# A change to a kernel

A Trainium2 kernel in raw Bass. Each change is traced through the code before it is run; then its result is given, and at the end why.

## The inputs

From the reference program:

~~~python
D_MODEL = 1024
BATCH = 1
SEQ = 256
DEPTH = 2
GRID_W = 64
Q_BLOCK = 128
HEAD_DIM = 64
ROPE_THETA = 10000.0
EPS = 1e-6
NEG_INF = -1e30
A_HEADS = 8
A_KV_HEADS = 2
B_HEADS = 8
B_BRANCHES = ((128, 1), (512, 4), (2048, 16))
NUM_BUCKETS = 32
REL_MAX_DISTANCE = 1024
C_HEADS = 16
C_Q_RANK = 256
C_KV_RANK = 128
C_NOPE_DIM = 64
C_ROPE_DIM = 32
C_V_DIM = 64
D_FF = 4 * D_MODEL
A_Q_W = A_HEADS * HEAD_DIM
A_KV_W = A_KV_HEADS * HEAD_DIM
B_W = B_HEADS * HEAD_DIM
AB_IN_W = A_Q_W + 2 * A_KV_W + 3 * B_W
AB_OUT_IN = A_Q_W + B_W
C_DOWN_W = C_Q_RANK + C_KV_RANK + C_ROPE_DIM
C_QK_DIM = C_NOPE_DIM + C_ROPE_DIM
C_OUT_IN = C_HEADS * C_V_DIM
N_EVEN = (DEPTH + 1) // 2
N_ODD = DEPTH // 2
N_EVEN_2 = (DEPTH + 1) // 2
N_ODD_2 = DEPTH // 2
MIX_WIDTH = D_MODEL
HALF = MIX_WIDTH // 2
ML_HEADS = 4
ML_HD = HALF // ML_HEADS
ML_CHUNK = 64
FOX_HEADS = 8
FOX_HD = HALF // FOX_HEADS
FOX_QBLOCK = 128
SSM_HEADDIM = 64
SSM_HEADS = HALF // SSM_HEADDIM
SSM_GROUPS = 2
SSM_CONV = 4
def setup_inputs(seed=0):
    out = dict(first_inputs(seed))
    for name, value in second_inputs(seed + 1).items():
        if name != "x":
            out[name + "_2"] = value
    return out
def setup_inputs(seed=0):
    import zlib
    import numpy as np
    out = dict(_drawn_inputs(seed))
    spreads = {}
    factors = {'norm_mix_g': 7.033,
     'a_q_norm_g': 8.0,
     'a_k_norm_g': 8.0,
     'c_q_norm_g': 8.0,
     'c_kv_norm_g': 8.0,
     'ev_ml_norm_2': 8.0,
     'od_conv_b_2': 8.0,
     'od_d_skip_2': 8.0,
     'od_ssm_norm_2': 8.0,
     'od_pool_b_2': 8.0,
     'od_pool_scale_2': 3.003,
     'ffn_conv_b_2': 6.512}
    for name, (base, spread) in spreads.items():
        noise = np.random.default_rng([zlib.crc32(name.encode()), seed]).standard_normal(out[name].shape)
        drawn = base * np.exp(spread * noise) if base else spread * noise
        out[name] = __import__('jax').numpy.asarray(drawn.astype(out[name].dtype))
    for name, factor in factors.items():
        out[name] = (out[name] * factor).astype(out[name].dtype)
    return out
~~~

## The kernel

This version passes the check below. Parts that the changes do not touch are left out, as marked.

~~~python
import math
from contextlib import ExitStack
import numpy as np
import concourse.bass as bass
import concourse.mybir as mybir
F32 = mybir.dt.float32
F32R = mybir.dt.float32r
ACT = mybir.ActivationFunctionType
ALU = mybir.AluOpType
AX = mybir.AxisListType
P = 128
T = 256
TT = T // P
# ... lines 14 to 19 left out
RMS_EPS, LN_EPS = 1e-6, 1e-5
ALPHA = 4.0 ** 0.25
RAW, CUT = 3, 4
AHEAD = 3
CW = 2048
# ... lines 25 to 31 stand in the diff
START, _n = {}, 0
for _name, _k in STREAM:
    START[_name] = _n
    _n += _k
CHUNKS = _n
PARTS = [("mix_g", 16), ("mlp_g", 16), ("final_g", 8), ("aq_g", 1), ("aq_gs", 1), ("ak_g", 1), ("ak_gs", 1),
# ... lines 38 to 45 left out
NPAR = _n
# ... lines 47 to 53 left out
def build(nc, x, stream, params, consts, onehot, logc, relb, evb_row, ln_rows, pool_w, pool_mat, vec_row, vec_scratch, out):
    with ExitStack() as ctx:
# ... lines 56 to 58 left out
        def S(name):
            if name not in sems:
                sems[name] = ctx.enter_context(nc.semaphore(name))
            return sems[name]
        bank = [ctx.enter_context(nc.psum_tensor(f"bank{b}", [P, 512], F32)) for b in range(8)]
        raw = sb("raw", [P, RAW, CW])
        w_hi = sb("w_hi", [P, CUT, 8, 256], F32R)
        w_lo = sb("w_lo", [P, CUT, 8, 256], F32R)
        xs = sb("xs", [P, DT, 2, T], F32R)
        xs_hi, xs_lo = xs[:, :, 0, :], xs[:, :, 1, :]
        h = sb("h", [P, DT, T])
        par = sb("par", [P, NPAR])
# ... lines 71 to 75 left out
        tb = sb("tb", [P, 2, 512])
# ... lines 77 to 92 left out
        sq = carve(2048, "p (k t) -> p k t", t=T)
        yb = carve(2048, "p (k t) -> p k t", t=T)
        prob = carve(1024, "p (b n) -> p b n", b=2)
        probT = carve(1024, "p (b n) -> p b n", b=2)
        prob3 = [prob[:, 0, :], prob[:, 1, :], tb[:, 0, :]]
        prob4 = [prob[:, 0, :], prob[:, 1, :], tb[:, 0, :], tb[:, 1, :]]
        r_q, eps_col = small[:, 24:40], small[:, 16:18]
        mixer = used[0]
        qa = carve(1536, "p (k t) -> p k t", t=T)
        qb = carve(2048, "p (k t) -> p k t", t=T)
# ... lines 103 to 109 stand in the diff
        vc = carve(2048, "p (s n) -> p s n", s=TT)
        used[0] = mixer
        ef = carve(5120, "p (k t) -> p k t", t=T)
        ve = carve(2048, "p (s n) -> p s n", s=TT)
        evb = yb.rearrange("p k t -> p (k t)")[:, 0:1024]
# ... lines 115 to 138 left out
        r_bc, eps_s, r_col = rstd[:, :], mu[:, :], small[:, 60:62]
# ... lines 140 to 152 left out
        def pc(name, i=0, rows=P):
            return par[0:rows, COL[name] + i:COL[name] + i + 1]
        def cc(name, n, rows=P):
            return con[0:rows, CC[name]:CC[name] + n]
        eye, ones = cc("eye", 128), cc("ones", 128)
        def over(ap, n, where=1):
            if where == 1:
                return ap.unsqueeze(1).to_broadcast([ap.shape[0], n, ap.shape[1]])
            return ap.unsqueeze(2).to_broadcast([ap.shape[0], ap.shape[1], n])
# ... lines 162 to 170 left out
        fills = [0] * 8
# ... lines 172 to 174 left out
        made = {}
        def claim(pe, key):
            while turn[0] % 8 >= rotating[0]:
                turn[0] += 1
            b = turn[0] % 8
            turn[0] += 1
            return claim_bank(pe, key, b)
        def claim_bank(pe, key, b):
            if fills[b]:
                pe.wait_ge(S(f"bank{b}_drained"), fills[b])
# ... lines 185 to 188 left out
        def filled(ins, key):
            b = made[key][0]
            fcount[b] += 1
            ins.then_inc(S(f"bank{b}_filled"), 1)
            made[key][2:] = [f"bank{b}_filled", fcount[b]]
        def filled_by_chunk(key, c):
            made[key][2:] = ["chunk_used", c + 1]
        def full(eng, key):
            b, _, s, n = made[key]
            eng.wait_ge(S(s), n)
            return bank[b]
        def drained(ins, key):
            return ins.then_inc(S(f"bank{made[key][0]}_drained"), 1)
# ... lines 202 to 207 stand in the diff
            mm = nc.tensor.matmul
            def chunk(c):
                pe.wait_ge(S("w_lo_ready"), c + 1)
                return w_hi[:, c % CUT], w_lo[:, c % CUT]
            def used_up(ins):
                ins.then_inc(S("chunk_used"), 1)
            def three(out, lh, ll, rh, rl, start, stop):
                mm(out, lh, rh, start=start, stop=False, skip_group_check=True)
                mm(out, lh, rl, start=False, stop=False, skip_group_check=True)
                return mm(out, ll, rh, start=False, stop=stop, skip_group_check=True)
            def dense(name, rows, first=0, tiles=2, wait=None, pairs=False, tiles_in=tuple(range(8)), between=lambda i: None,
                      after=lambda i: None, src=(xs_hi, xs_lo)):
                for i in range(first, rows):
                    c = START[name] + i
                    hi, lo = chunk(c)
                    o = claim(pe, (name, i))
                    nt = tiles if i == rows - 1 else 2
                    stepwise = i == 0 and wait is not None
                    order = [(j, k) for k in tiles_in for j in range(nt)] if stepwise else \
                        [(j, k) for j in range(nt) for k in range(8)]
                    for j, k in order:
                        if not stepwise and (j, k) == (1, 0):
                            between(i)
                        if stepwise and pairs and j == 0 and k % 2 == 0:
                            pe.wait_ge(S("xs_ready"), XS[wait] - 3 + tiles_in.index(k) // 2)
                        if stepwise and not pairs and j == 0:
                            pe.wait_ge(S("xs_ready"), XS[wait] - 7 + tiles_in.index(k))
                        s = slice(j * P, (j + 1) * P)
                        last = three(o[:, j * T:(j + 1) * T], hi[:, k, s], lo[:, k, s], src[0][:, k, :],
                                     src[1][:, k, :], start=(k == tiles_in[0] and not j) if stepwise else k == 0, stop=(k == 7))
                    used_up(last)
                    filled_by_chunk((name, i), c)
                    after(i)
            def dense_beside(name, rows, first=0, wait=None, tiles_in=tuple(range(8))):
                for i in range(first, rows):
                    c = START[name] + i
                    hi, lo = chunk(c)
                    o = [claim(pe, (name, i)), claim(pe, (name, i, "second"))]
                    stepwise = i == 0 and wait is not None
                    order = [(j, k) for k in tiles_in for j in range(2)] if stepwise else [(j, k) for j in range(2) for k in range(8)]
                    for j, k in order:
                        if stepwise and j == 0 and k % 2 == 0:
                            pe.wait_ge(S("xs_ready"), XS[wait] - 3 + tiles_in.index(k) // 2)
                        s = slice(j * P, (j + 1) * P)
                        mm(o[j][:, :], hi[:, k, s], xs[:, k, :, :].rearrange("p a t -> p (a t)"), start=(k == tiles_in[0]), stop=False,
                           skip_group_check=True)
# ... lines 254 to 259 left out
            def half_piece(name, part, j, src):
                c = START[name] + 2 * part + j // 4
                hi, lo = half_views(c)
                key = (name, part, j // 2)
# ... lines 264 to 275 left out
            def last_half(name, i, src, wait, sums=lambda: None):
                c = START[name] + 2
                hi, lo = half_views(c)
# ... lines 279 to 287 left out
                hi, lo = half_views(c + 1)
# ... lines 289 to 314 left out
            def down_by_tokens(name, kt, ready, i):
                chunks, o = 2 * kt // 4, {}
                for c in range(chunks):
                    hi, lo = half_views(START[name] + c)
                    steps = [(u, t) for u in range(4) for t in range(TT)] if c < chunks - 1 else \
                        [(u, t) for t in range(TT) for u in range(4)]
                    for u, t in steps:
                        n, k = divmod(4 * c + u, kt)
                        key = (name, 2 * n + t)
# ... lines 324 to 334 left out
            def token_major(name, blocks, wait):
                for n in range(blocks):
                    o = [claim(pe, (name, n, t)) for t in range(TT)]
                    for kb in range(2):
                        c = START[name] + 2 * n + kb
                        hi, lo = chunk(c)
                        hi = hi.rearrange("p a b -> p (a b)").rearrange("p (k n) -> p k n", k=4)
                        lo = lo.rearrange("p a b -> p (a b)").rearrange("p (k n) -> p k n", k=4)
# ... lines 343 to 350 left out
            def down(name, kt, ready, per, after):
                for c in range(kt * 4 // 8):
                    hi, lo = chunk(START[name] + c)
                    for u in range(8 * c, 8 * c + 8):
                        n, k = divmod(u, kt)
                        if n == 0 and k % per == 0:
                            pe.wait_ge(S("hidden_ready"), ready + k // per + 1)
# ... lines 358 to 369 left out
            def token_sums(i):
                o = claim(pe, ("ssq", i))
                pe.wait_ge(S("squares_summed"), i + 1)
                for j in range(2):
                    last = mm(o[:, 0:T], ones, squares[:, j * T:(j + 1) * T], start=(j == 0), stop=(j == 1))
                if i in (0, 2, 4):
                    for t in range(TT):
                        for j in range(2):
                            last = mm(o[:, T + t:T + t + 1], squares[:, j * T + t * P:j * T + (t + 1) * P], ones[:, 0:1],
                                      start=(j == 0), stop=(j == 1))
                filled(last, ("ssq", i))
            def project(name, wait):
                dense(name, 4, wait=wait, src=(xo_hi, xo_lo))
# ... lines 383 to 425 stand in the diff
                o = claim(pe, ("vb", n)) if t == 0 else bank[made[("vb", n)][0]]
                s = slice(t * P, (t + 1) * P)
                for k in range(8):
                    last = three(o[:, t * T:(t + 1) * T], xs_hi[:, k, s], xs_lo[:, k, s], hi[:, k, :], lo[:, k, :],
                                 start=(k == 0), stop=(k == 7))
# ... lines 431 to 437 stand in the diff
            def b_tile(n, j):
                c = START["b_qk"] + n if n < 3 else START["b_qk3"]
                hi, lo = chunk(c)
                o = claim(pe, ("b_qk", n)) if j == 0 else bank[made[("b_qk", n)][0]]
                s = slice(j * P, (j + 1) * P)
                for k in range(8):
                    last = three(o[:, j * T:(j + 1) * T], hi[:, k, s], lo[:, k, s], xs_hi[:, k, :], xs_lo[:, k, :],
# ... lines 445 to 448 left out
            def first_half(name, m, wait):
                c = START[name] + m // 2
                hi, lo = (x.rearrange("p a b -> p (a b)").rearrange("p (j k n) -> p j k n", j=4, k=4) for x in chunk(c))
                if m == 0:
                    pe.wait_ge(S("xs_ready"), XS[wait] - 4)
# ... lines 454 to 464 left out
            def second_half(name, k, wait, tiles):
                c = START[name] + 2 + (k - 4) // 2
                hi, lo = (x.rearrange("p a b -> p (a b)").rearrange("p (k j n) -> p k j n", k=2, j=8) for x in chunk(c))
                pe.wait_ge(S("xs_ready"), XS[wait] - 7 + k)
# ... lines 469 to 481 left out
            def pair_scores(name, p, q, k, gate=None):
                o = [claim(pe, (name, "S", 2 * p + e)) for e in range(2)]
                last = [None, None]
                for t in range(TT):
                    for e in range(2):
                        i = 2 * p + e
                        last[e] = mm(o[e][:, t * T:(t + 1) * T], q(i)[:, t * P:(t + 1) * P], k(i), start=gate is None or t == 0,
                                     stop=gate is None, skip_group_check=gate is not None)
                if gate:
                    for t in range(TT):
                        for e in range(2):
                            row, rows = gate(2 * p + e)
                            last[e] = mm(o[e][:, t * T:(t + 1) * T], row, rows, start=False, stop=(t == 1), skip_group_check=True)
                for e in range(2):
                    filled(last[e], (name, "S", 2 * p + e))
# ... lines 497 to 505 left out
            def pair_values(name, p, base, v, probT=probT):
                for e in range(2):
                    evacuated(pe, (name, "T", 2 * p + e))
                o = claim(pe, (name, "O", p))
                for s in range(TT):
                    for e in range(2):
                        last = mm(o[64 * e:64 * e + 64, 0:T], v(2 * p + e, s), probT[:, e, s * T:(s + 1) * T],
                                  start=(s == 0), stop=(s == 1))
                last.then_inc(S("pair_pv"), 1)
                made[(name, "O", p)][2:] = ["pair_pv", base // 2 + p + 1]
            def ab_step(p):
                if p < 4:
                    pe.wait_ge(S("qa_ready"), p // 2 + 1)
                    pe.wait_ge(S("ka_ready"), 1)
# ... lines 520 to 526 stand in the diff
                    b_tile(0, 0)
                elif p < 4:
                    b_tile(p - 1, 1)
                elif p == 4:
                    v_tile(1, 1)
# ... lines 532 to 549 left out
                elif p == 8:
                    second_half("ab_out", 6, "ab", range(4))
                if p == 1:
                    evacuated(pe, "va")
                elif p in (5, 7):
                    evacuated(pe, ("vb", (p - 5) // 2))
# ... lines 556 to 562 stand in the diff
                    second_half("ab_out", 7, "ab", range(8))
            for p in range(9):
                ab_step(p)
            def opened(name, wait, banks, sums):
                for i in range(4):
# ... lines 568 to 570 left out
                    hi, lo = (x.rearrange("p a b -> p (a b)").rearrange("p (k j n) -> p k j n", k=2, j=8) for x in chunk(c))
                    pe.wait_ge(S("xs_ready"), XS[wait] - 3 + i)
# ... lines 573 to 588 left out
            dense("c_down", 3, tiles=1, wait="n2", pairs=True, between=lambda c: token_sums(2) if c == 1 else None)
# ... lines 590 to 599 left out
            def uq(n):
                c = START[f"c_uq{n // 4}"]
                hi, lo = (x.rearrange("p a b -> p (a b)").rearrange("p (k n) -> p k n", k=2) for x in chunk(c))
# ... lines 603 to 613 left out
            def kn(n):
                hi, lo = (x.rearrange("p a b -> p (a b)") for x in chunk(START["c_ukv"]))
# ... lines 616 to 621 left out
            def c_values(n):
                c = START["c_ukv"]
                hi, lo = (x.rearrange("p a b -> p (a b)") for x in chunk(c))
# ... lines 625 to 894 left out
        def _(act):
            af = nc.scalar.activation
            chain = [0]
            def link(ins):
                chain[0] += 1
                ins.then_inc(S("act_chain"), 1)
                act.wait_ge(S("act_chain"), chain[0])
            def cut(c):
                if c >= CHUNKS:
                    return
                act.wait_ge(S(f"raw{c % RAW}"), 16 * (c // RAW + 1))
                if c >= CUT:
                    act.wait_ge(S("chunk_used"), c - CUT + 1)
                af(w_hi[:, c % CUT].rearrange("p a b -> p (a b)"), raw[:, c % RAW, :], ACT.Copy)\
                    .then_inc(S("w_hi_ready"), 1)
# ... lines 910 to 918 left out
            def high_pair(n, src, g):
                for j in range(2):
                    ins = af(xs_hi[:, 2 * n + j, :], src[:, j * T:(j + 1) * T], ACT.Copy,
                             scale=pc(g[0], g[1] + 2 * n + j))
                ins.then_inc(S("xs_hi"), 1)
            def square_pair(n, src):
                af(sums[:, :] if n == 0 else squares, src, ACT.Square).then_inc(S("pair_squared"), 1)
# ... lines 926 to 965 left out
            def norm(i):
                g, b, p0 = ln_par(i)
                for t in range(TT):
# ... lines 969 to 974 left out
                    if i == 8:
                        key = last_piece(i, 0, t)
                        drained(af(token_half(0, t), by_tile(bank[made[key][0]][:, :]), ACT.Identity, **factor), key)
                        continue
                    key = last_piece(i, 1, t)
                    o = bank[made[key][0]]
                    for n in PAIRS if t == 0 else (0, 1):
                        src = token_pair(n, t) if n < 2 else by_tile(o[:, (n - 2) * T:(n - 1) * T])
# ... lines 983 to 987 left out
                def affine(n):
                    o = full(act, ("turn", i, n))
                    for j in range(2):
                        k = 2 * n + j
                        af(o[:, j * T:(j + 1) * T], o[:, j * T:(j + 1) * T], ACT.Identity, bias=pc(b, p0 + k),
                           scale=pc(g, p0 + k)).then_inc(S("affine_act"), 1)
# ... lines 994 to 1006 left out
            def mlp(name, opened=False):
                hb = HT[name]
                def high(i):
                    act.wait_ge(S("squared"), SQ[name] + i + 1)
                    af(hT_hi[:, 2 * i:2 * i + 2, :].rearrange("p a b -> p (a b)"), bank[made[(name, i)][0]][:, :],
                       ACT.Copy).then_inc(S("hidden_hi"), 1)
                for i in range(17):
                    if i >= 1:
                        high(i - 1)
                    if i < 16:
# ... lines 1017 to 1019 left out
                        if opened and i < 6:
# ... lines 1021 to 1023 left out
                            af(tb[:, i % 2, :], o[:, :], ACT.Relu).then_inc(S("relu"), 1)
                        else:
                            evacuated(act, (name, i, "second"))
                            af(o[:, :], tb[:, i % 2, :], ACT.Relu).then_inc(S("relu"), 1)
# ... lines 1028 to 1030 left out
            def gated(name, layer):
                def first(i):
# ... lines 1033 to 1035 left out
                    for j in range(2):
                        t = 22 * j + i
                        af(gate[i % 2][:, j * T:(j + 1) * T], tb[:, i % 2, j * T:(j + 1) * T], ACT.Identity,
                           bias=pc("fcb", 44 * layer + t), scale=pc("fcw", 132 * layer + 88 + t)).then_inc(S("tap2"), 1)
# ... lines 1040 to 1042 left out
                for i in range(23):
# ... lines 1044 to 1046 left out
                    if i >= 1:
# ... lines 1048 to 1050 left out
                        af(hT_hi[:, a, :], gate[a % 2][:, 0:T], ACT.Copy).then_inc(S("hidden_hi"), 1)
# ... lines 1052 to 1057 left out
                        load_rows(n)
            def chunks(name, n):
                for i in range(n):
                    cut(START[name] + i + AHEAD)
# ... lines 1062 to 1098 stand in the diff
            warm(ACT.Exp)
            act.wait_ge(S("vec_stored"), 16)
            for t in range(TT):
                for a in range(4):
                    src = bass.AP(vec_scratch.tensor, 255 - P * t - 32 * a, [[511, 32], [512 * 32, 8], [1, T]])
                    act.dma_start(biasB[32 * a:32 * a + 32, :, t, :], src).then_inc(S("bias_loaded"), 16)
            def v_copies(n):
# ... lines 1106 to 1108 left out
                drained(ins, ("vb", n))
# ... lines 1110 to 1114 left out
                    pair_exps("AB", p, 0, lambda i, t: r_q[:, 2 * i + t:2 * i + t + 1])
                elif p < 8:
                    pair_exps("AB", p, 0)
# ... lines 1118 to 1140 left out
            for n, g in enumerate([("cq_g", 0), ("ckv_g", 0)]):
# ... lines 1142 to 1144 left out
                ins.then_inc(S("xs_hi"), 1)
                act.wait_ge(S("xs_ready"), XS["cq"] - 1 + n)
                drained(af(c_sq[:, 2 * n:2 + n, :].rearrange("p a b -> p (a b)"), o[:, 0:(2 - n) * T], ACT.Square),
# ... lines 1148 to 1339 left out
        def _(dve):
            v = nc.vector
            chain = [0]
            def link(ins):
                chain[0] += 1
                ins.then_inc(S("dve_chain"), 1)
                dve.wait_ge(S("dve_chain"), chain[0])
            xh = [0]
            def rest(dst, src, hi):
                xh[0] += 1
                dve.wait_ge(S("xs_hi"), xh[0])
                return v.tensor_tensor(dst, src, hi.bitcast(F32), ALU.subtract)
            def low_pair(n, src, g):
                xh[0] += 1
                dve.wait_ge(S("xs_hi"), xh[0])
                for j in range(2):
                    k = 2 * n + j
                    ins = v.scalar_tensor_tensor(xs_lo[:, k, :], src[:, j * T:(j + 1) * T], pc(g[0], g[1] + k),
                                                 xs_hi[:, k, :].bitcast(F32), ALU.mult, ALU.subtract)
                ins.then_inc(S("xs_ready"), 1)
# ... lines 1360 to 1397 left out
            def norm(i, factor=None):
                def piece(n, t):
# ... lines 1400 to 1415 left out
                    at = 12 * t + 6 * n
# ... lines 1417 to 1451 left out
                key = last_piece(i, 1, 1)
# ... lines 1453 to 1483 left out
            def fold(name, i):
                for j, key in enumerate([(name, i), (name, i, "second")]):
                    o = full(dve, key)
                    ins = v.tensor_reduce(tb[:, i % 2, j * T:(j + 1) * T], o[:, :].rearrange("p (a t) -> p t a", a=2), AX.X, ALU.add)
                    if j or name in HT2:
                        drained(ins, key)
            def mlp(name, norm_of):
                hb = HT[name]
                def low(i):
# ... lines 1493 to 1498 left out
                    v.engine_nop().then_inc(S("hidden_ready"), 1)
                for i in range(17):
# ... lines 1501 to 1504 left out
                    if i < 16:
                        dve.wait_ge(S("relu"), SQ[name] + i + 1)
                        o = bank[made[(name, i)][0]]
                        v.tensor_tensor(o[:, :], tb[:, i % 2, :], o[:, :], ALU.mult).then_inc(S("squared"), 1)
                    if i == 2:
                        inverse_square(norm_of)
            def gated(name, layer):
                hb, tp = HT[name], TAP[name]
                for i in range(23):
# ... lines 1514 to 1527 left out
                    if i < 22:
# ... lines 1529 to 1531 left out
                        for tap in (1, 2):
                            for j in range(2):
                                ti = 22 * j + i
                                ins = v.scalar_tensor_tensor(t[:, j, tap:T], u[:, j, 0:T - tap],
                                                             pc("fcw", 132 * layer + 44 * (2 - tap) + ti),
                                                             t[:, j, tap:T], ALU.mult, ALU.add)
                                if (tap, j) == (2, 1):
                                    ins.then_inc(S("tapped"), 1)
                                else:
# ... lines 1541 to 1560 stand in the diff
            dve.wait_ge(S("rooted"), 1)
# ... lines 1562 to 1605 stand in the diff
                for i in (2 * p, 2 * p + 1):
                    b = base + i
                    o = full(dve, (name, "S", i))
                    nm = small[:, 2 * (b % 4):2 * (b % 4) + 2]
# ... lines 1610 to 1617 left out
            def pair_probs(name, p, base):
                for i in (2 * p, 2 * p + 1):
# ... lines 1620 to 1625 left out
                    v.tensor_tensor(pr, pr, over(rc, T, 2), ALU.mult).then_inc(S("prob_ready"), 1)
                    dve.wait_ge(S("prob_ready"), b + 1)
            def pair_low(name, p, dst, xs0):
                o = full(dve, (name, "O", p))
                drained(rest(dst[1][:, xs0 + p, :], o[:, 0:T], dst[0][:, xs0 + p, :]), (name, "O", p))
                evacuated(dve, (name, "O", p))
                v.engine_nop().then_inc(S("xs_ready"), 1)
# ... lines 1633 to 1980 left out
            for n in range(2):
                o = bank[made[("pool", n)][0]]
                xh[0] += 1
                dve.wait_ge(S("xs_hi"), xh[0])
# ... lines 1985 to 1988 left out
                v.engine_nop().then_inc(S("xs_ready"), 1)
# ... lines 1990 to 2009 left out
        def _(pool):
            def low(c, slot_r, slot_c):
                pool.wait_ge(S("w_hi_ready"), c + 1)
# ... lines 2013 to 2022 left out
            for c in range(CHUNKS // body * body, CHUNKS):
                low(c, c % RAW, c % CUT)
            evacuated(pool, last_piece(8, 0, 0))
            pool.wait_ge(S("ln_rows_loaded"), 16 * 4)
            first = token_half(0, 0)
            nc.gpsimd.tensor_tensor(first, first, ln_g[:, 0:4, :], ALU.mult).then_inc(S("first_gained"), 1)
            pool.wait_ge(S("first_gained"), 1)
# ... lines 2030 to 2039 stand in the diff
            sp.dma_start(prob.rearrange("p b n -> p (b n)")[0:8, 512:1024], logc).then_inc(S("const_loaded"), 16)
            sp.dma_start(tb[0:32, 0, 0:8], relb).then_inc(S("const_loaded"), 16)
            sp.dma_start(pw[:, :, :], pool_w).then_inc(S("const_loaded"), 16)
            body = RAW * CUT
            rounds = (CHUNKS - RAW) // body
            with nc.sync.Fori(0, rounds) as i:
                for j in range(body):
                    sp.wait_ge(S("w_lo_ready"), i * body + j + 1)
                    sp.dma_start(raw[:, j % RAW, :], stream[bass.ds(i * body + j + RAW, 1)].rearrange("a p n -> (a p) n"))\
                        .then_inc(S(f"raw{j % RAW}"), 16)
            for c in range(RAW + rounds * body, CHUNKS):
                sp.wait_ge(S("w_lo_ready"), c - RAW + 1)
                sp.dma_start(raw[:, c % RAW, :], stream[c]).then_inc(S(f"raw{c % RAW}"), 16)
            for n, t, done, count in ((1, 0, "result_dve", 1), (0, 0, "result_pool", 1), (1, 1, "result_dve", 2),
                                      (0, 1, "result_dve", 3)):
                sp.wait_ge(S(done), count)
                sp.dma_start(out[:, 4 * n:4 * n + 4, t * P:(t + 1) * P], token_half(n, t)).then_inc(S("stored"), 16)
            sp.wait_ge(S("stored"), 16 * 4)
# ... lines 2058 to 2107 left out
        full = np.where((q[:, None] <= q[None, :]) & (q[:, None] > q[None, :] - w), 1 / np.minimum(q + 1, w).astype(f)[None, :], 0)
        full = full - np.eye(T, dtype=f)
        mat[:, g, 0:T], mat[:, g, T:] = full[:P], full[P:, P:]
    return c, onehot, np.ascontiguousarray(np.broadcast_to(logc, (8, 512))), mat
def by_output(w):
    n = w.shape[1]
    return w.reshape(8, P, n // 256, 256).transpose(2, 1, 0, 3).reshape(-1, P, CW)
def by_unit(w):
    kt = w.shape[0] // P
    return w.reshape(kt, P, 4, 256).transpose(2, 0, 1, 3).reshape(-1, 8, P, 256).transpose(0, 2, 1, 3).reshape(-1, P, CW)
# ... lines 2118 to 2120 left out
def by_input_half(w):
    first = w[:512].reshape(4, P, 2, 4, P).transpose(2, 1, 3, 0, 4).reshape(2, P, CW)
    second = w[512:].reshape(2, 2, P, 8, P).transpose(0, 2, 1, 3, 4).reshape(2, P, CW)
    return np.concatenate([first, second])
def by_opened(w):
    return np.concatenate([w[:, :1024].reshape(4, 2, P, 8, P).transpose(0, 2, 1, 3, 4).reshape(4, P, CW), by_output(w[:, 1024:])])
# ... lines 2127 to 2131 left out
def padded(*parts, width):
    w = np.concatenate(parts, 1)
    return np.concatenate([w, np.zeros((w.shape[0], width - w.shape[1]), w.dtype)], 1)
def lay_out(i):
    ab = i["ab_w_in"][0]
    qa, ka, va, qb, kb, vb = np.split(ab, np.cumsum([512, 128, 128, 512, 512]), axis=1)
# ... lines 2138 to 2145 left out
    ukv = i["c_w_ukv"][0].reshape(128, 16, 128)
    ukv = np.concatenate([ukv[:, :, :64].reshape(128, 1024), ukv[:, :, 64:].reshape(128, 1024)], 1)[None]
    ev = i["ev_w_in_2"][0]
    cuts = np.cumsum([512, 512, 512, 512, 4, 4, 512, 512, 512])
    mq, mk, mv, mo, mi, mf, fq, fk, fv, ff = np.split(ev, cuts, axis=1)
    bq, bk, bv, bo, bi, bf, bfq, bfk, bfv, bff = np.split(i["ev_b_in_2"][0], cuts)
# ... lines 2152 to 2162 stand in the diff
        "gates": by_output(padded(padded(mf, ff, width=128), mi, width=256)),
        "ev_mv": by_block(mv), "ev_fv": by_block(fv), "ev_qk": by_output(np.concatenate([mq, mk], 1)),
        "ev_mo": by_output(mo), "ev_fqk": by_output(np.concatenate([x[:, P * n:P * n + P] for n in range(4) for x in (fq, fk)], 1)),
        "ev_out": by_half(i["ev_w_out_2"][0], 0), "fup0": by_output(up[0]), "fdown0": by_token_unit(i["ffn_w_down_2"][0]),
        "dt": by_output(padded(dt, width=256)), "od_xbc": by_output(xbc), "od_pool": by_block(pl), "od_z": by_output(z),
        "od_out": by_half(i["od_w_out_2"][0], 1), "fup1": by_output(up[1]), "fdown1": by_token_unit(i["ffn_w_down_2"][1]),
# ... lines 2169 to 2171 left out
    stream = np.concatenate([parts[name] for name, _ in STREAM])
    par = np.zeros((P, NPAR), np.float32)
# ... lines 2174 to 2226 left out
~~~

## The check

Each version is built for the chip and then run in the instruction-level simulator with its race detector on. The run must end, and the outputs must be finite and agree with the reference within bounds. A version can fail by a data race, a semaphore race, a deadlock, NaN or inf, wrong values, a read of memory that it has not written, or a refusal by the build. The simulator fills memory that was never written with NaN and refuses most reads of bytes that still belong to an earlier tile. The race detector takes semaphore waits and drains, with what follows from them, as order. Queue order serves between TensorE's matmuls and transposes, except in the row-tile case below; on another engine it does not order a compute instruction's write after an earlier compute instruction's read, whatever the distance. It also counts as data races, when nothing orders them, two engines on one PSUM bank and 32-partition quadrant, reads included; two matmuls from different row tiles of one tiling mode into one bank and quadrant; and two Pool instructions in which different Q7 cores both read or both write the same 16 partitions, the cores being counted from each operand's start partition. A wait on an engine's compute instruction covers its earlier compute instructions. Most reads of SBUF or PSUM bytes last written under another tensor's name are refused, padding included.

## Change 1, to the kernel above

~~~diff
--- before.py
+++ after.py
@@ -25,7 +25,7 @@
 PIECES = 4
 PAIRS = (0, 2, 1, 3)
 TILES = (0, 1, 4, 5, 2, 3, 6, 7)
-STREAM = [("ab_k", 1), ("ab_q", 2), ("va", 1), ("vb", 1), ("b_qk", 3), ("vb1", 1), ("b_qk3", 1), ("ab_out", 4), ("up0", 16), ("down0", 16),
+STREAM = [("ab_kv", 1), ("ab_q", 2), ("vb", 1), ("b_qk", 3), ("vb1", 1), ("b_qk3", 1), ("ab_out", 4), ("up0", 16), ("down0", 16),
           ("c_down", 3), ("c_uq0", 1), ("c_ukv", 1), ("c_uq1", 1), ("c_out", 4), ("up1", 16), ("down1", 16),
           ("gates", 1), ("ev_mv", 2), ("ev_qk", 4), ("ev_mo", 2), ("ev_fv", 2), ("ev_fqk", 4), ("ev_out", 4), ("fup0", 22), ("fdown0", 11),
           ("dt", 1), ("od_xbc", 4), ("od_pool", 2), ("od_z", 2), ("od_out", 4), ("fup1", 22), ("fdown1", 11)]
@@ -103,7 +103,7 @@
         v0 = carve(1280, "p (s n) -> p s n", s=TT)
         biasB = carve(4096, "p (h t k) -> p h t k", h=8, t=TT)
         lg = carve(1024, "p (b n) -> p b n", b=2)
-        k_std = sq[:, 4:6, :]
+        raws = yb[:, 0:6, :]
         used[0] = mixer
         qc = carve(4096, "p (k t) -> p k t", t=T)
         kc = carve(4096, "p (k t) -> p k t", t=T)
@@ -202,6 +202,9 @@
         def evacuated(eng, key):
             b, n, _, _ = made[key]
             eng.wait_ge(S(f"bank{b}_drained"), n)
+        for n in range(4):
+            fills[3 + n] += 1
+            made[("x_gained", n)] = [3 + n, fills[3 + n], None, None]
         block = ctx.enter_context(nc.Block())
         @block.tensor
         def _(pe):
@@ -383,43 +386,59 @@
             def keep_gate_banks(name):
                 rotating[0] = 6
                 gate_free[name] = fills[6:8]
-            pe.wait_ge(S("base_loaded"), 32)
-            def sums_and_bias(c):
-                if c == 0:
-                    token_sums(0)
-                    pe.wait_ge(S("const_loaded"), 16 * 5)
-                    o = claim(pe, "relb")
-                    filled(mm(o[0:8, :], tb[0:32, 0, 0:8], probT.rearrange("p b n -> p (b n)")[0:32, 0:512],
-                              start=True, stop=True), "relb")
+            def high_products(c, key, first):
+                pe.wait_ge(S("w_hi_ready"), c + 1)
+                o = claim(pe, key)
+                if first:
+                    for src, ready in ((xs_hi, "xs_hi"), (xs_lo, "xs_ready")):
+                        for k in range(8):
+                            if k % 2 == 0:
+                                pe.wait_ge(S(ready), k // 2 + 1)
+                            for j in range(2):
+                                mm(o[:, j * T:(j + 1) * T], w_hi[:, c % CUT, k, j * P:(j + 1) * P], src[:, k, :],
+                                   start=(src is xs_hi and k == 0 and j == 0), stop=False, skip_group_check=True)
                 else:
-                    pe.wait_ge(S("ka_sq"), 1)
-                    o = claim(pe, "ka_ssq")
-                    filled(mm(o[:, :], cc("blk", 128), sq[:, 4:6, :].rearrange("p k t -> p (k t)"), start=True, stop=True), "ka_ssq")
-                    swapped(2)
+                    for j in range(2):
+                        for k in range(8):
+                            for src in (xs_hi, xs_lo):
+                                mm(o[:, j * T:(j + 1) * T], w_hi[:, c % CUT, k, j * P:(j + 1) * P], src[:, k, :],
+                                   start=(src is xs_hi and k == 0 and j == 0), stop=False, skip_group_check=True)
+            def low_products(c, key):
+                _, lo = chunk(c)
+                o = bank[made[key][0]]
+                for j in range(2):
+                    for k in range(8):
+                        last = mm(o[:, j * T:(j + 1) * T], lo[:, k, j * P:(j + 1) * P], xs_hi[:, k, :], start=False, stop=(k == 7),
+                                  skip_group_check=True)
+                used_up(last)
+                filled_by_chunk(key, c)
             def swapped(n):
                 o = claim(pe, ("qa_swap", n))
-                filled(mm(o[:, :], cc("perm", 128), qa[:, 2 * n:2 * n + 2, :].rearrange("p k t -> p (k t)"),
-                          start=True, stop=True), ("qa_swap", n))
-            dense("ab_k", 1, wait="n0", pairs=True)
-            dense("ab_q", 2, between=sums_and_bias)
-            hi, lo = chunk(START["va"])
+                if n == 2:
+                    filled(mm(o[:, 0:T], cc("perm", 128), raws[:, 4, :], start=True, stop=True), ("qa_swap", n))
+                else:
+                    filled(mm(o[:, :], cc("perm", 128), raws[:, 2 * n:2 * n + 2, :].rearrange("p k t -> p (k t)"),
+                              start=True, stop=True), ("qa_swap", n))
+            high_products(START["ab_kv"], ("ab_kv", 0), True)
+            low_products(START["ab_kv"], ("ab_kv", 0))
+            high_products(START["ab_q"], ("ab_q", 0), False)
+            pe.wait_ge(S("base_loaded"), 16)
+            token_sums(0)
+            pe.wait_ge(S("const_loaded"), 16 * 5)
+            o = claim(pe, "relb")
+            filled(mm(o[0:8, :], tb[0:32, 0, 0:8], probT.rearrange("p b n -> p (b n)")[0:32, 0:512], start=True, stop=True), "relb")
+            low_products(START["ab_q"], ("ab_q", 0))
+            high_products(START["ab_q"] + 1, ("ab_q", 1), False)
+            pe.wait_ge(S("ka_copied"), 1)
+            pe.wait_ge(S("ka_sq"), 1)
+            o = claim(pe, "ka_ssq")
+            filled(mm(o[:, 0:T], cc("blk", 128), sq[:, 4, :], start=True, stop=True), "ka_ssq")
+            swapped(2)
             o = claim(pe, "va")
             for t in range(TT):
-                for k in range(8):
-                    s = slice(t * P, (t + 1) * P)
-                    last = three(o[:, t * P:(t + 1) * P], xs_hi[:, k, s], xs_lo[:, k, s], hi[:, k, 0:P], lo[:, k, 0:P],
-                                 start=(k == 0), stop=(k == 7))
-            used_up(last)
-            filled_by_chunk("va", START["va"])
-            pe.wait_ge(S("qa_sq"), 1)
-            swapped(0)
-            swapped(1)
-            o = claim(pe, "qa_sums")
-            for t in range(TT):
-                for n in range(4):
-                    last = mm(o[:, 4 * n + t:4 * n + t + 3:2], sq[:, n, t * P:(t + 1) * P], cc("blk", 128)[:, 0:128:64],
-                              start=True, stop=True)
-            filled(last, "qa_sums")
+                last = nc.tensor.transpose(o[:, t * P:(t + 1) * P], raws[:, 5, t * P:(t + 1) * P], eye)
+            filled(last, "va")
+            low_products(START["ab_q"] + 1, ("ab_q", 1))
             def v_tile(n, t):
                 c = START[("vb", "vb1")[n]]
                 hi, lo = chunk(c)
@@ -431,7 +450,18 @@
                 if t == 1:
                     used_up(last)
                     filled_by_chunk(("vb", n), c)
+            pe.wait_ge(S("qa_copied"), 1)
+            swapped(0)
             v_tile(0, 0)
+            pe.wait_ge(S("qa_copied"), 2)
+            swapped(1)
+            pe.wait_ge(S("qa_sq"), 2)
+            o = claim(pe, "qa_sums")
+            for t in range(TT):
+                for n in range(4):
+                    last = mm(o[:, 4 * n + t:4 * n + t + 3:2], sq[:, n, t * P:(t + 1) * P], cc("blk", 128)[:, 0:128:64],
+                              start=True, stop=True)
+            filled(last, "qa_sums")
             v_tile(0, 1)
             def half(ap, i):
                 return ap[64 * (i % 2):64 * (i % 2) + 64]
@@ -520,7 +550,7 @@
                 elif p < 8:
                     evacuated(pe, ("b_qk", p - 4))
                 if p < 4:
-                    pair_scores("AB", p, lambda i: half(qa, i)[:, i // 2, :], lambda i: half(qa, i)[:, 4 + i // 4, :])
+                    pair_scores("AB", p, lambda i: half(qa, i)[:, i // 2, :], lambda i: half(qa, i)[:, 4, :])
                 elif p < 8:
                     pair_scores("AB", p, lambda i: half(qb, i)[:, i // 2 - 4, :], lambda i: half(qb, i)[:, i // 2, :])
                 if p == 0:
@@ -556,7 +586,7 @@
                 if p == 8:
                     turn[0] += 4
                 if p >= 1:
-                    pair_values("AB", p - 1, 0, (lambda i, s: v0[:, s, 64 * (i // 4):64 * (i // 4) + 64]) if p <= 4 else
+                    pair_values("AB", p - 1, 0, (lambda i, s: v0[:, s, 64 * (i % 2):64 * (i % 2) + 64]) if p <= 4 else
                                 (lambda i, s: v0[:, s, 64 * i - 384:64 * i - 320]))
                 if p == 8:
                     second_half("ab_out", 6, "ab", range(4, 8))
@@ -1062,37 +1092,40 @@
             def pair_of_h(n):
                 return h[:, 2 * n:2 * n + 2, :].rearrange("p a b -> p (a b)")
             cut(0)
-            act.wait_ge(S("x_loaded"), 16)
-            act.wait_ge(S("base_loaded"), 32)
+            act.wait_ge(S("par_loaded"), 16)
             for n in range(4):
+                act.wait_ge(S(f"x{n // 2}_loaded"), 16)
                 high_pair(n, pair_of_h(n), ("mix_g", 0))
+            square_pair(0, pair_of_h(0))
+            square_pair(1, pair_of_h(1))
             cut(1)
-            for n in range(4):
-                if n >= 2:
-                    act.wait_ge(S("squares_free"), n - 1)
-                square_pair(n, pair_of_h(n))
+            act.wait_ge(S("squares_free"), 1)
+            square_pair(2, pair_of_h(2))
             cut(2)
+            act.wait_ge(S("squares_free"), 2)
+            square_pair(3, pair_of_h(3))
             warm(ACT.Sqrt)
             act.wait_ge(S("const_loaded"), 16 * 5)
-            for n, (table, g) in enumerate([("cosA", "aq_g"), ("sinA", "aq_gs"), ("cosA", "ak_g"), ("sinA", "ak_gs")]):
-                ins = af(lg[:, n // 2, n % 2 * T:(n % 2 + 1) * T], cc(table, T), ACT.Copy, scale=pc(g))
+            for n, (table, g) in enumerate([("cosA", "ak_g"), ("sinA", "ak_gs"), ("cosA", "aq_g"), ("sinA", "aq_gs")]):
+                at = (n + 2) % 4
+                ins = af(lg[:, at // 2, at % 2 * T:(at % 2 + 1) * T], cc(table, T), ACT.Copy, scale=pc(g))
             ins.then_inc(S("tables"), 1)
-            cut(START["ab_k"] + AHEAD)
             act.wait_ge(S("ka_copied"), 1)
-            af(sq[:, 4:6, :], qa[:, 4:6, :], ACT.Square).then_inc(S("ka_sq"), 1)
+            af(sq[:, 4, :], raws[:, 4, :], ACT.Square).then_inc(S("ka_sq"), 1)
             root_of_sums(0)
-            cut(START["ab_q"] + AHEAD)
+            cut(START["ab_kv"] + AHEAD)
             evacuated(act, "relb")
             act.dma_start(vec_row, prob.rearrange("p b n -> p (b n)")[0:8, 0:512]).then_inc(S("row_stored"), 16)
-            cut(START["ab_q"] + 1 + AHEAD)
             act.wait_ge(S("ka_mean"), 1)
             o = bank[made["ka_ssq"][0]]
-            drained(af(k_std.rearrange("p a b -> p (a b)"), o[:, :], ACT.Sqrt), "ka_ssq")
-            act.wait_ge(S("qa_copied"), 1)
-            af(sq[:, 0:4, :], qa[:, 0:4, :], ACT.Square).then_inc(S("qa_sq"), 1)
+            af(o[:, 0:T], o[:, 0:T], ACT.Sqrt).then_inc(S("k_rooted"), 1)
+            cut(START["ab_q"] + AHEAD)
+            for n in range(2):
+                act.wait_ge(S("qa_copied"), n + 1)
+                af(sq[:, 2 * n:2 * n + 2, :], raws[:, 2 * n:2 * n + 2, :], ACT.Square).then_inc(S("qa_sq"), 1)
+            cut(START["ab_q"] + 1 + AHEAD)
             act.wait_ge(S("row_stored"), 16)
             act.dma_start(vec_scratch, vec_row.unsqueeze(1).to_broadcast([8, 32, 512])).then_inc(S("vec_stored"), 16)
-            chunks("va", 1)
             cut(START["vb"] + AHEAD)
             act.wait_ge(S("r_mean"), 1)
             af(r_q, r_q, ACT.Sqrt, scale=64.0).then_inc(S("r_rooted"), 1)
@@ -1541,20 +1574,31 @@
                                     link(ins)
             def hb2(name):
                 return HT2[name]
-            dve.wait_ge(S("base_loaded"), 32)
             link(v.memset(small[:, :], 0.0))
+            dve.wait_ge(S("par_loaded"), 16)
             for n in range(4):
-                low_pair(n, h[:, 2 * n:2 * n + 2, :].rearrange("p a b -> p (a b)"), ("mix_g", 0))
+                dve.wait_ge(S(f"x{n // 2}_loaded"), 16)
+                o = bank[made[("x_gained", n)][0]]
+                for j in range(2):
+                    ins = v.tensor_scalar(o[:, j * T:(j + 1) * T], h[:, 2 * n + j, :], pc("mix_g", 2 * n + j), None, ALU.mult)
+                ins.then_inc(S("x_scaled"), 1)
+                dve.wait_ge(S("x_scaled"), n + 1)
+                rest(xs_lo[:, 2 * n:2 * n + 2, :], o[:, :].rearrange("p (a b) -> p a b", a=2),
+                     xs_hi[:, 2 * n:2 * n + 2, :]).then_inc(S("xs_ready"), 1)
+                dve.wait_ge(S("xs_ready"), n + 1)
+                drained(v.engine_nop(), ("x_gained", n))
             for n in range(1, 4):
                 add_squares(0, n)
                 if n < 3:
                     v.engine_nop().then_inc(S("squares_free"), 1)
             def pair_of(n, ap=qa):
                 return ap[:, 2 * n:2 * n + 2, :]
-            o = full(dve, ("ab_k", 0))
-            drained(v.tensor_copy(pair_of(2).rearrange("p a b -> p (a b)"), o[:, :]), ("ab_k", 0))
-            evacuated(dve, ("ab_k", 0))
-            v.engine_nop().then_inc(S("ka_copied"), 1)
+            ka = qa[:, 4, :]
+            tabs = [lg[:, 0, 0:T], lg[:, 0, T:2 * T], lg[:, 1, 0:T], lg[:, 1, T:2 * T]]
+            o = full(dve, ("ab_kv", 0))
+            v.tensor_copy(raws[:, 4:6, :].rearrange("p a b -> p (a b)"), o[:, :]).then_inc(S("ka_copied"), 1)
+            dve.wait_ge(S("tables"), 1)
+            drained(v.tensor_tensor(ka, o[:, 0:T], tabs[2], ALU.mult), ("ab_kv", 0))
             o = full(dve, "relb")
             drained(v.tensor_tensor(prob.rearrange("p b n -> p (b n)")[0:8, 0:512], o[0:8, :],
                                     prob.rearrange("p b n -> p (b n)")[0:8, 512:1024], ALU.add), "relb")
@@ -1562,44 +1606,44 @@
             o = full(dve, ("ssq", 0))
             link(v.tensor_scalar(eps_col, o[:, T:T + 2], RMS_EPS / D, RMS_EPS ** 2, ALU.mult, ALU.add))
             inverse_root(0)
-            o = full(dve, ("ab_q", 0))
-            drained(v.tensor_copy(pair_of(0).rearrange("p a b -> p (a b)"), o[:, :]), ("ab_q", 0))
-            tabs = [lg[:, 0, 0:T], lg[:, 0, T:2 * T], lg[:, 1, 0:T], lg[:, 1, T:2 * T]]
-            dve.wait_ge(S("tables"), 1)
-            def rope(n, c, s):
+            def cosine(n):
+                o = full(dve, ("ab_q", n))
+                v.tensor_copy(pair_of(n, raws).rearrange("p a b -> p (a b)"), o[:, :]).then_inc(S("qa_copied"), 1)
+                drained(v.tensor_tensor(pair_of(n), o[:, :].rearrange("p (a b) -> p a b", a=2), over(tabs[0], 2), ALU.mult), ("ab_q", n))
+            def sine(n):
                 o = full(dve, ("qa_swap", n))
                 o = o[:, :].rearrange("p (a b) -> p a b", a=2)
-                link(v.tensor_tensor(o, o, over(s, 2), ALU.mult))
-                link(v.tensor_tensor(pair_of(n), pair_of(n), over(c, 2), ALU.mult))
-                return drained(v.tensor_tensor(pair_of(n), pair_of(n), o, ALU.add), ("qa_swap", n))
+                link(v.tensor_tensor(o, o, over(tabs[1], 2), ALU.mult))
+                evacuated(dve, ("ab_q", n))
+                drained(v.tensor_tensor(pair_of(n), pair_of(n), o, ALU.add), ("qa_swap", n))
+                evacuated(dve, ("qa_swap", n))
+                v.engine_nop().then_inc(S("qa_ready"), 1)
+            cosine(0)
             o = full(dve, "ka_ssq")
-            o = o[:, :].rearrange("p (j t) -> p j t", j=2)
-            v.scalar_tensor_tensor(o, o, 1.0 / 64, over(eps_s, 2), ALU.mult, ALU.add).then_inc(S("ka_mean"), 1)
-            rope(2, tabs[2], tabs[3])
-            o = full(dve, ("ab_q", 1))
-            drained(v.tensor_copy(pair_of(1).rearrange("p a b -> p (a b)"), o[:, :]), ("ab_q", 1))
-            for i in range(2):
-                evacuated(dve, ("ab_q", i))
-            v.engine_nop().then_inc(S("qa_copied"), 1)
-            evacuated(dve, "ka_ssq")
-            link(v.reciprocal(k_std, k_std))
-            evacuated(dve, ("qa_swap", 2))
-            v.tensor_tensor(pair_of(2), pair_of(2), k_std, ALU.mult).then_inc(S("ka_ready"), 1)
+            v.scalar_tensor_tensor(o[:, 0:T], o[:, 0:T], 1.0 / 64, eps_s, ALU.mult, ALU.add).then_inc(S("ka_mean"), 1)
+            o = full(dve, ("qa_swap", 2))
+            link(v.tensor_tensor(o[:, 0:T], o[:, 0:T], tabs[3], ALU.mult))
+            evacuated(dve, ("ab_kv", 0))
+            drained(v.tensor_tensor(ka, ka, o[:, 0:T], ALU.add), ("qa_swap", 2))
             o = full(dve, "va")
             for t in range(TT):
                 ins = v.tensor_scalar(v0[:, t, 0:P], o[:, t * P:(t + 1) * P], r_col[:, t:t + 1], None, ALU.mult)
             drained(ins, "va")
-            rope(0, tabs[0], tabs[1])
-            evacuated(dve, ("qa_swap", 0))
-            v.engine_nop().then_inc(S("qa_ready"), 1)
+            o = bank[made["ka_ssq"][0]]
+            dve.wait_ge(S("k_rooted"), 1)
+            link(v.reciprocal(o[:, 0:T], o[:, 0:T]))
+            evacuated(dve, ("qa_swap", 2))
+            drained(v.tensor_tensor(ka, ka, o[:, 0:T], ALU.mult), "ka_ssq")
+            evacuated(dve, "ka_ssq")
+            v.engine_nop().then_inc(S("ka_ready"), 1)
+            cosine(1)
+            sine(0)
             o = full(dve, "qa_sums")
             drained(v.scalar_tensor_tensor(r_q.rearrange("p (i t) -> p i t", t=2), o[:, 0:16].rearrange("p (i t) -> p i t", t=2),
                                            1.0 / 64, over(eps_col, 8), ALU.mult, ALU.add), "qa_sums")
             evacuated(dve, "qa_sums")
             v.engine_nop().then_inc(S("r_mean"), 1)
-            rope(1, tabs[0], tabs[1])
-            evacuated(dve, ("qa_swap", 1))
-            v.engine_nop().then_inc(S("qa_ready"), 1)
+            sine(1)
             dve.wait_ge(S("r_rooted"), 1)
             link(v.reciprocal(r_q, r_q))
             def pair_maxima(name, p, base, bias, factor=None):
@@ -2030,10 +2074,12 @@
             nc.gpsimd.tensor_tensor(first, first, ln_b[:, 0:4, :], ALU.add).then_inc(S("result_pool"), 1)
         @block.sync
         def _(sp):
-            sp.dma_start(h[:, :, :], x).then_inc(S("x_loaded"), 16)
+            sp.dma_start(raw[:, 0, :], stream[0]).then_inc(S("raw0"), 16)
+            sp.dma_start(par[:, :], params).then_inc(S("par_loaded"), 16)
+            for n in range(2):
+                sp.dma_start(h[:, 4 * n:4 * n + 4, :], x[:, 4 * n:4 * n + 4, :]).then_inc(S(f"x{n}_loaded"), 16)
             sp.dma_start(con[:, 0:256], consts[:, 0:256]).then_inc(S("base_loaded"), 16)
-            sp.dma_start(par[:, :], params).then_inc(S("base_loaded"), 16)
-            for c in range(RAW):
+            for c in range(1, RAW):
                 sp.dma_start(raw[:, c, :], stream[c]).then_inc(S(f"raw{c}"), 16)
             sp.dma_start(con[:, 256:NCON], consts[:, 256:NCON]).then_inc(S("const_loaded"), 16)
             sp.dma_start(probT.rearrange("p b n -> p (b n)")[0:32, 0:512], onehot).then_inc(S("const_loaded"), 16)
@@ -2152,11 +2198,13 @@
     od = i["od_w_in_2"][0]
     z, xbc, dt, pl = np.split(od, np.cumsum([512, 1024, 8]), axis=1)
     up = i["ffn_w_up_2"].reshape(2, 1024, 2, 22, P).transpose(0, 1, 3, 2, 4).reshape(2, 1024, 5632)
+    heads = np.arange(512).reshape(2, 4, 64).transpose(1, 0, 2).reshape(-1)
+    ab_out = np.concatenate([i["ab_w_out"][0][:512][heads], i["ab_w_out"][0][512:]])
     b_qk = by_output(np.concatenate([x[:, P * n:P * n + P] for n in range(4) for x in (qb, kb)], 1))
     parts = {
-        "ab_k": by_output(np.concatenate([ka[:, :64], ka[:, :64], ka[:, 64:], ka[:, 64:]], 1)), "ab_q": by_output(qa),
-        "b_qk": b_qk[:3], "b_qk3": b_qk[3:], "vb": by_output(vb)[:1], "vb1": by_output(vb)[1:], "va": by_output(padded(va, width=256)),
-        "ab_out": by_input_half(i["ab_w_out"][0]), "up0": by_opened(i["mlp_w1"][0]), "down0": by_unit(i["mlp_w2"][0]),
+        "ab_kv": by_output(np.concatenate([ka, va], 1)), "ab_q": by_output(qa[:, heads]),
+        "b_qk": b_qk[:3], "b_qk3": b_qk[3:], "vb": by_output(vb)[:1], "vb1": by_output(vb)[1:],
+        "ab_out": by_input_half(ab_out), "up0": by_opened(i["mlp_w1"][0]), "down0": by_unit(i["mlp_w2"][0]),
         "c_down": by_output(padded(cd[:, :384], kr, kr, kr, kr, *[kr[:, swap]] * 4, width=768)),
         "c_uq0": uq[0:1], "c_ukv": ukv, "c_uq1": uq[1:2], "c_out": by_input_half(i["c_w_out"][0]), "up1": by_opened(i["mlp_w1"][1]),
         "down1": by_unit(i["mlp_w2"][1]),
~~~

### Trace

1. The diff in order.
 - STREAM: `ab_k` and `va` merge into `ab_kv`, one chunk fewer.
 - Arena: `k_std` goes, and `raws = yb[:, 0:6, :]` arrives.
 - Setup: banks 3 to 6 are entered in `fills` and `made` under `("x_gained", n)`.
 - PE: `high_products`/`low_products`, swaps from `raws`, va by transpose, and a new order of swaps, `vb` and `qa_sums`.
 - Scores and values: K tile 4, V column `64 * (i % 2)`.
 - Act: per-half x waits, squares and cuts reordered, K root in PSUM, `qa_sq` in two steps.
 - DVE: scaled x in PSUM, then `cosine`, `sine` and the K chain.
 - Sync: loads split. Host: head permutation.

2. Chunk numbering. The old STREAM totals 186 and the new one 185. `rounds` goes from 183//12 = 15 to 182//12 = 15. Pool's tail starts at 180 and now ends at 185. Act cuts 0, 1, 2, then 0+3 = 3, 1+3 = 4, 5, and `START["vb"]`+3 = 6, so no chunk is skipped. PE's `used_up` runs chunk 0, 1, 2, then 3 for `vb`, matching `filled_by_chunk` values c+1. The count holds.

3. Could splitting high and low free a weight slot too early? `high_products` waits `w_hi_ready` c+1, and only `low_products` increments `chunk_used`. cut(4) reuses slot 0 after `chunk_used` >= 1, which follows both uses of chunk 0. PE matmuls complete in order by the Trainium skill's TensorE page, so the high ones are covered.

4. PSUM flags for `ab_kv`. `start` is true only for xs_hi, k=0, j=0. The Trainium skill's PSUM page says that clears the whole bank's bits on the written quadrants. The j=1 columns therefore find clear bits at k=0 and overwrite, then accumulate. `low_products` never starts. The intervening `ssq` and `relb` groups use other banks. The sums are right.

5. Bank accounting. Assuming the rotation begins at bank 0 and skips bank 7, claims run: ab_kv 0, ab_q0 1, ssq 2, relb 3, ab_q1 4, ka_ssq 5, qa_swap2 6, va 0, qa_swap0 1, vb0 2, qa_swap1 3, qa_sums 4. Banks 3 to 6 carry `fills` = 1 from x_gained, so relb waits `bank3_drained` >= 1. DVE issues one `drained(v.engine_nop(), ...)` per n, after `dve.wait_ge(S("xs_ready"), n + 1)`. For these claims `full` counts `fcount` or `chunk_used`, which x_gained never touches. Twelve claims replace twelve, so later rotation keeps phase.

6. x_gained itself. Two `tensor_scalar` writes go to PSUM fp32, and the second increments `x_scaled`; the wait covers both. `rest` then subtracts `xs_hi` after its `xs_hi` wait, with one PSUM input and one SBUF input. `xh` still advances by four and `xs_ready` by four, so the XS constants stay valid. `h` is read after `x{n//2}_loaded` by both engines, and `par` after `par_loaded` at 16. Nothing printed needs the old 32 on `base_loaded`: PE waits 16 before `ones`. The five `const_loaded` DMAs remain.

7. Squares. Act writes `sums` at n=0 and `squares` at n=1, then waits `squares_free` 1 for n=2 and 2 for n=3. DVE posts those after `add_squares` 1 and 2. No overwrite precedes its reader.

8. The K path. DVE copies 512 columns into `raws[:, 4:6, :]` and posts `ka_copied`; then it waits `tables` and writes `ka` with `tabs[2]`. Act's loop gives `at` = 2, 3, 0, 1, so cosA with ak_g sits in `tabs[2]` and sinA with ak_gs in `tabs[3]`. PE waits `ka_copied` and `ka_sq` before `blk`, the swap and the transpose, so every byte of raws 4 and 5 is written before it is read. The transpose is fp32 data against fp32 `eye` into fp32 PSUM and gives tokens on partitions, as `v0` expects.

9. Does Act meet DVE on bank 5? DVE's mean posts `ka_mean`; Act's in-place Sqrt waits on it and posts `k_rooted`; DVE waits on that before `reciprocal`. In between DVE touches banks 6 and 0 only. The reciprocal is linked, and `evacuated(dve, ("qa_swap", 2))` orders `ka`. `ka_ready` follows `evacuated(dve, "ka_ssq")`. The handoff is strict.

10. The Q path: is there a cycle? PE waits `qa_copied` 1, posted by `cosine(0)`, which needs only `chunk_used` 2 and earlier DVE work. `cosine(1)` sits after `k_rooted`; Act reaches that root after cut(3) and relb, neither needing `qa_copied`. PE runs `v_tile(0, 0)` meanwhile with chunk 3, already cut. `qa_copied` 2 then frees `swapped(1)`, Act's second square posts `qa_sq` 2, and `qa_sums` follows. `sine(0)` needs only swap 0. Act's cut(6) needs `chunk_used` 3, posted before PE waits for `qa_copied`. No cycle appears.

11. `sine(n)`: the PSUM product is linked, `evacuated(dve, ("ab_q", n))` covers the cosine write, and the final add is drained and waited before `qa_ready`. Pairs p = 0, 1 need `qa_ready` 1 (tiles 0, 1), and p = 2, 3 need 2.

12. vb0 moves from bank 4 to bank 2, so the next claimant of bank 2 waits for `v_copies(0)` two claims earlier than before. Act's call to `v_copies` is left out. The values for pair p-1 are issued at step p, and only p == 5 waits for vb0 explicitly. With scores taking 5 and 6 and `b_qk` 0, bank 2 falls at step 1, the same step in which bank 4 fell. The printed lines show no cycle.

13. Head order. `heads` is 0, 4, 1, 5, 2, 6, 3, 7. Tile i//2 half i%2 therefore uses KV head i%2, matching `half(qa, i)[:, 4, :]` and `64 * (i % 2)`. Output position 2p+e meets `ab_w_out` rows permuted by the same array. `r_q` is indexed by position throughout. Gains, perm and rope tables are per dimension within a head.

14. `raws` in `yb`: the carves for sq, yb, prob and the mixer are disjoint, so `qa`, `lg` and `biasB` do not overlap it. Where `squares` lives and when `evb` is loaded are left out; no printed line writes yb at this time.

15. Weighing: no fault follows from the printed lines. The riskiest new access is the in-place K root in bank 5 shared by DVE and Act, closed by `act.wait_ge(S("ka_mean"), 1)` and `dve.wait_ge(S("k_rooted"), 1)`. The remaining doubt is the unseen users of yb and the earlier need for vb0's drain. The forecast is a pass.

Verdict before the run: it passes the check (chance of passing: 80 in 100).

### Result

The version passed the check. It also gave the right result on a Trainium2 chip.

## Why change 1 passed

A near version failed with a semaphore race:

~~~text
SemaphoreRace: Activation (I-8494) waits for semaphore $152 x_loaded >= 16, which can be met by SP (I-13000) (incremented it to 16) and also by SP (I-13001) (incremented it to 32): on hardware the wait may pass after either.
~~~

From that version to this one:

~~~diff
--- before.py
+++ after.py
@@ -1095,5 +1095,5 @@
             act.wait_ge(S("par_loaded"), 16)
             for n in range(4):
-                act.wait_ge(S("x_loaded"), 16 * (n // 2 + 1))
+                act.wait_ge(S(f"x{n // 2}_loaded"), 16)
                 high_pair(n, pair_of_h(n), ("mix_g", 0))
             square_pair(0, pair_of_h(0))
@@ -1575,9 +1575,8 @@
             def hb2(name):
                 return HT2[name]
-            dve.wait_ge(S("base_loaded"), 32)
             link(v.memset(small[:, :], 0.0))
             dve.wait_ge(S("par_loaded"), 16)
             for n in range(4):
-                dve.wait_ge(S("x_loaded"), 16 * (n // 2 + 1))
+                dve.wait_ge(S(f"x{n // 2}_loaded"), 16)
                 o = bank[made[("x_gained", n)][0]]
                 for j in range(2):
@@ -2079,5 +2078,5 @@
             sp.dma_start(par[:, :], params).then_inc(S("par_loaded"), 16)
             for n in range(2):
-                sp.dma_start(h[:, 4 * n:4 * n + 4, :], x[:, 4 * n:4 * n + 4, :]).then_inc(S("x_loaded"), 16)
+                sp.dma_start(h[:, 4 * n:4 * n + 4, :], x[:, 4 * n:4 * n + 4, :]).then_inc(S(f"x{n}_loaded"), 16)
             sp.dma_start(con[:, 0:256], consts[:, 0:256]).then_inc(S("base_loaded"), 16)
             for c in range(1, RAW):
~~~

The first half of x is where this change could most easily have broken. `h` used to arrive in one DMA on `x_loaded`; now two DMAs fill tiles 0 to 3 and 4 to 7. ScalarE and VectorE start on pairs 0 and 1 while the second may still be in flight.

What keeps it right is one semaphore per DMA: `.then_inc(S(f"x{n}_loaded"), 16)`, with both engines waiting `S(f"x{n // 2}_loaded"), 16`. Each semaphore has a single DMA behind its 16, so reaching it means that half has landed.

The near version put both DMAs on `x_loaded` and waited `16 * (n // 2 + 1)`. Its message names that wait at 16 on Activation, I-8494, met by I-13000 or by I-13001. VectorE's matching wait carries the same fault, likely; the message names only Activation.

The checker's rule is in the message. The Trainium skill's DMA page gives the chip's reason: a DMA's semaphore counts completions from several engines, so increments of a second DMA in flight can fill the first one's count, and stale bytes were seen. Whether this near version would misread on a chip was not run.

The near version also kept `dve.wait_ge(S("base_loaded"), 32)`, though the only printed increment is now 16. By the printed lines that wait could not end (not run). The passing version lacks it.

The trace in hindsight. The forecast was right. Step 6 decided it, quoting `x{n//2}_loaded` on both engines and dismissing the old 32 on `base_loaded`. It did not ask why two semaphores are needed, and step 15 named the K root as the riskiest access instead.

Step 10: "`sine(0)` needs only swap 0" is false: `sine` also has `evacuated(dve, ("ab_q", n))` and follows `cosine(1)`, which needs `chunk_used` 3. No cycle results.

Step 4 puts "The intervening `ssq` and `relb` groups" within `ab_kv`; they stand within the `ab_q` 0 group, and nothing is claimed between the high and low products of `ab_kv`. The sums are unaffected, as the banks differ.

Step 14: "no printed line writes yb at this time" is false: `raws` is `yb[:, 0:6, :]`, and the copies into it are printed.

Steps 7, 12 and 14 rested on left-out lines: `add_squares`, the claims between scores and values, `carve` and `squares`. The pass settles in the simulator the doubts about yb's other users and vb0's earlier drain.

To carry over. When one load is split into several DMAs whose parts are awaited separately, check that each part has its own semaphore, or that each later part's increment is ordered after the earlier part's increment or after the wait for it, and that every old wait's count still matches the increments left on its semaphore.
